# A change to a kernel

A Trainium2 kernel in raw Bass. Each change is traced through the code before it is run; then its result is given, and at the end why.

## The inputs

From the reference program:

~~~python
D_MODEL = 1024
BATCH = 1
SEQ = 256
DEPTH = 2
HEAD_DIM = 64
ROT_DIM = HEAD_DIM // 4
ROPE_THETA = 500000.0
A_HEADS = D_MODEL // HEAD_DIM
A_KV_HEADS = 4
A_GROUP = A_HEADS // A_KV_HEADS
CMP_BLOCK = 32
CMP_STRIDE = 16
CMP_HID = 256
SLC_BLOCK = 64
N_SEL = 16
NSA_WIN = 512
Q_BLOCK = 128
A_Q = A_HEADS * HEAD_DIM
A_KV = A_KV_HEADS * HEAD_DIM
A_SPLITS = tuple(A_Q + i * A_KV for i in range(7))
A_IN = A_Q + 6 * A_KV + 3 * A_HEADS
B_HEADS = D_MODEL // HEAD_DIM
B_KV_HEADS = 2
B_GROUP = B_HEADS // B_KV_HEADS
SWA_WIN = 128
SWA_BLOCK = 128
B_Q = B_HEADS * HEAD_DIM
B_KV = B_KV_HEADS * HEAD_DIM
D_FF = 2816
N_EXPERTS = 8
TOP_K = 2
D_FF_EXPERT = 3584
MOE_BLOCK = 128
N_A_LAYERS = DEPTH // 2
N_B_LAYERS = DEPTH - N_A_LAYERS
N_DENSE = (DEPTH + 1) // 2
N_MOE = DEPTH // 2
ALPHA = (2 * DEPTH) ** 0.25
BETA = (8 * DEPTH) ** -0.25
LN_EPS = 1e-5
NEG = -1e30
FORCE = 1e9
kernel_name = "yoco_nsa_swa_sink_moe_deepnorm"
_drawn_inputs = setup_inputs
def setup_inputs(seed: int = 0) -> dict:
    key = jax.random.key(seed)
    ks = jax.random.split(key, 20)
    f32 = jnp.float32
    nrm = lambda k, shape, s: jax.random.normal(k, shape, f32) * s
    return {
        "x": nrm(ks[0], (BATCH, SEQ, D_MODEL), 1.0),
        "positions": jnp.arange(SEQ, dtype=jnp.int32)[None, :] + jax.random.randint(ks[1], (BATCH, 1), 0, 4096, dtype=jnp.int32),
        "w_in_a": nrm(ks[2], (N_A_LAYERS, D_MODEL, A_IN), D_MODEL ** -0.5),
        "w_out_a": nrm(ks[3], (N_A_LAYERS, A_Q, D_MODEL), BETA * A_Q ** -0.5),
        "cmp_pos": nrm(ks[4], (N_A_LAYERS, 2, CMP_BLOCK, HEAD_DIM), 0.1),
        "cmp_w1": nrm(ks[5], (N_A_LAYERS, 2, CMP_BLOCK * HEAD_DIM, CMP_HID), (CMP_BLOCK * HEAD_DIM) ** -0.5),
        "cmp_w2": nrm(ks[6], (N_A_LAYERS, 2, CMP_HID, HEAD_DIM), CMP_HID ** -0.5),
        "w_kv_shared": nrm(ks[7], (D_MODEL, 2 * B_KV), D_MODEL ** -0.5),
        "w_q_b": nrm(ks[8], (N_B_LAYERS, D_MODEL, B_Q), D_MODEL ** -0.5),
        "w_out_b": nrm(ks[9], (N_B_LAYERS, B_Q, D_MODEL), BETA * B_Q ** -0.5),
        "sinks_b": nrm(ks[10], (N_B_LAYERS, B_HEADS), 0.5),
        "ln_g": 1.0 + nrm(ks[11], (DEPTH, 2, D_MODEL), 0.02),
        "ln_b": nrm(ks[12], (DEPTH, 2, D_MODEL), 0.02),
        "dense_w_in": nrm(ks[13], (N_DENSE, D_MODEL, 2 * D_FF), D_MODEL ** -0.5),
        "dense_w_out": nrm(ks[14], (N_DENSE, D_FF, D_MODEL), BETA * D_FF ** -0.5),
        "moe_router": nrm(ks[15], (N_MOE, D_MODEL, N_EXPERTS), D_MODEL ** -0.5),
        "moe_w_in": nrm(ks[16], (N_MOE, N_EXPERTS, D_MODEL, 2 * D_FF_EXPERT), D_MODEL ** -0.5),
        "moe_w_out": nrm(ks[17], (N_MOE, N_EXPERTS, D_FF_EXPERT, D_MODEL), BETA * D_FF_EXPERT ** -0.5),
    }
def setup_inputs(seed=0):
    import zlib
    import numpy as np
    out = dict(_drawn_inputs(seed))
    spreads = {}
    factors = {'cmp_pos': 3.519, 'sinks_b': 8.0}
    for name, (base, spread) in spreads.items():
        noise = np.random.default_rng([zlib.crc32(name.encode()), seed]).standard_normal(out[name].shape)
        drawn = base * np.exp(spread * noise) if base else spread * noise
        out[name] = __import__('jax').numpy.asarray(drawn.astype(out[name].dtype))
    for name, factor in factors.items():
        out[name] = (out[name] * factor).astype(out[name].dtype)
    return out
~~~

## The kernel

This version passes the check below. Parts that the changes do not touch are left out, as marked.

~~~python
from contextlib import ExitStack
import concourse.bass as bass
from concourse import mybir
from concourse.bass import ds
F32 = mybir.dt.float32
F32R = mybir.dt.float32r
BF16 = mybir.dt.bfloat16
I32 = mybir.dt.int32
ALU = mybir.AluOpType
ACT = mybir.ActivationFunctionType
X = mybir.AxisListType.X
P = 128
SEQ, D, HD = 256, 1024, 64
NT = SEQ // P
DC = D // P
# ... lines 16 to 21 left out
FF, FFE, NE = 2816, 3584, 8
# ... lines 23 to 26 left out
NEG = -1e30
# ... lines 28 to 49 left out
CAP = 96
GROUPS = CAP // 32
# ... lines 52 to 71 left out
    for pb, tiles in enumerate(order):
# ... lines 73 to 84 left out
JOBS_B = attention_jobs(("110011", "001111"), 1)
# ... lines 86 to 97 left out
STAGED_B, LATE_B = (3, 5), (5, 6)
# ... lines 99 to 106 left out
TURNS = {"cmpkv": 2, "slckv": 1, "winkv": 1, "gate": 1, "q0": 2, "q1": 2, "kv": 1, "qb0": 1, "qb1": 1}
def decoder_kernel(nc, x, positions, w_in_a, w_out_a, cmp_pos, cmp_w1, cmp_w2, w_kv_shared, w_q_b, w_out_b,
                   sinks_b, ln_g, ln_b, dense_w_in, dense_w_out, moe_router, moe_w_in, moe_w_out, out):
    ctx = ExitStack()
    with ctx:
        def sb(name, shape, dt=F32):
            return ctx.enter_context(nc.sbuf_tensor(name, shape, dt))
        def sem(name):
            return ctx.enter_context(nc.semaphore(name))
        ident = sb("ident", [P, P])
# ... lines 117 to 124 left out
        slots = sb("slots", [P, GROUPS, 4, 32])
        order = sb("order", [P, NT, NE])
# ... lines 127 to 131 left out
        ss = sb("ss", [P, NT, ROT])
        rot1 = sb("rot1", [P, 8, ROT])
        rot2 = sb("rot2", [P, 8, ROT])
        posr = sb("posr", [16, 2, P])
# ... lines 136 to 144 stand in the diff
        mx = sb("mx", [P, 4, 4])
        nb = sb("nb", [P, 4, 4])
        sn = sb("sn", [P, 4, 4])
        es = sb("es", [P, 4, 4])
# ... lines 149 to 155 left out
        lg = sb("lg", [P, 8, NT, NE])
        selb = sb("selb", [P, NT, NE], BF16)
        top = sb("top", [P, 12, NT, 1])
        slotx = sb("slotx", [P, NT, GROUPS * NE])
# ... lines 160 to 171 left out
        base = [-(-nc.sbuf_base // 64) * 64]
# ... lines 173 to 184 left out
        wh, whs = place(("wh", [P, SPLITS, UNIT], F32R), ("whs", [P, SPLITS, UNIT], F32))
        wl, wls = place(("wl", [P, SPLITS, UNIT], F32R), ("wls", [P, SPLITS, UNIT], F32))
        h = place(("h", [P, NT, D], F32))
        pre, cmp_l = place(("pre", [P, NT, D], F32), ("cmp_l", [P, 2, CMP_PAIRS, 64], F32R))
# ... lines 189 to 194 stand in the diff
            for x_ in shape:
                n *= x_
            v = (arena if of is None else of)[:, at:at + n]
            names = "abcd"[:len(shape)]
            if len(shape) > 1:
                v = v.rearrange(f"p ({' '.join(names)}) -> p {' '.join(names)}", **dict(zip(names[1:], shape[1:])))
            return v
        qT = room(0, 8, SEQ)
# ... lines 203 to 218 left out
        actTh = room(0, FF // P, SEQ, of=arena_r)
        actTl = room(5632, FF // P, SEQ, of=arena_r)
        silu = room(11264, 2, 512)
        xgT = room(0, DC, CAP)
        xg = room(768, GROUPS, 256)
        act = room(1536, GROUPS, BLOCK)
        actT = room(2880, 2, GROUPS, CHUNKS, 32)
        ysb = room(5568, GROUPS, 256)
# ... lines 227 to 232 stand in the diff
        bank = [ctx.enter_context(nc.psum_tensor(f"bank{i}", [P, 512], F32)) for i in range(8)]
        landed = [sem(f"landed{i}") for i in range(SLOTS)]
        rounded = sem("rounded")
# ... lines 236 to 244 left out
        ln_landed = sem("ln_landed")
        ident_ready = sem("ident_ready")
        consts = sem("consts")
        consts_step = sem("consts_step")
        dve_step = sem("dve_step")
        trig_in = sem("trig_in")
        trig = sem("trig")
        turned = sem("turned")
# ... lines 253 to 283 left out
        std_ready = sem("std_ready")
        h_ready = sem("h_ready")
        silu_ready = sem("silu_ready")
# ... lines 287 to 294 stand in the diff
        sel_ready = sem("sel_ready")
        ranked = sem("ranked")
        plan_ready = sem("plan_ready")
# ... lines 298 to 334 left out
        def start_item(sp, n):
# ... lines 336 to 346 left out
            elif kind in ("out_a", "out_b"):
                for b in range(2):
                    dst = slot[b * HD:(b + 1) * HD, :].rearrange("p (r n) -> p r n", r=4)
                    cols = slice(512 * c, 512 * c + 512)
                    src = out_a[b, :, k, :, cols] if kind == "out_a" else out_b[b, :, 4 * k:4 * k + 4, cols]
                    sp.dma_start(dst, src).then_inc(sig, 16)
            elif kind == "dense_in":
                at = k * FF + 256 * c
                sp.dma_start(slot.rearrange("p (c n) -> p c n", c=DC), d_in[:, :, at:at + 256]).then_inc(sig, 32)
            elif kind == "dense_out":
                sp.dma_start(slot.rearrange("p (c n) -> p c n", c=2), d_out[:, 2 * k:2 * k + 2, :]).then_inc(sig, 32)
            elif kind == "kv":
                sp.dma_start(slot.rearrange("p (c n) -> p c n", c=DC), kv_w).then_inc(sig, 32)
# ... lines 360 to 382 left out
        def moved(eng, n):
            if n >= 0:
                mine = [m for m in range(n + 1) if MOVER[m] == MOVER[n]]
                eng.wait_ge(moved_v if MOVER[n] == "v" else moved_a, len(mine))
# ... lines 387 to 410 left out
        T_JB = first_b[-1] + TURNS["kv"]
        job_b, late_b, T_H3 = number_turns(T_JB, JOBS_B, LATE_B, TURNS["qb1"])
        first_b += late_b
        T_END = T_H3 + 4
# ... lines 415 to 417 left out
        TBANK = [4 + n % 4 if n < first_a[8] else 4 + n % 2 for n in range(T_END)]
# ... lines 419 to 427 left out
        for first, banks, movers in ((T_X, (4, 5, 6, 7), "vvvv"), (T_H1, (4, 5, 6, 7), "aavv"),
                                     (T_H2, (0, 1, 4, 6), "aavv"), (T_H3, (4, 5, 6, 7), "aavv")):
# ... lines 430 to 433 left out
        def _(sp):
# ... lines 435 to 451 left out
            sp.dma_start(sink[:, :], sinks_b[0:1, :].to_broadcast([P, 16])).then_inc(small_landed, 16)
# ... lines 453 to 456 left out
            def expert_item(i, k, expert, first=False):
# ... lines 458 to 466 left out
                elif s == RING + 2:
                    sp.wait_ge(routed, 1)
# ... lines 469 to 505 left out
            for n in range(4):
                sp.wait_ge(h_ready, 12 + n + 1)
                tt, cols = n // 2, slice(512 * (n % 2), 512 * (n % 2) + 512)
                sp.dma_start(out[0, tt * P:tt * P + P, cols], h[:, tt, cols]).then_inc(done, 16)
            sp.wait_ge(done, 16 * 4)
        @block.gpsimd
        def _(pool):
            n = [0]
            def step(ins):
                n[0] += 1
                ins.then_inc(consts_step, 1)
                pool.wait_ge(consts_step, n[0])
# ... lines 518 to 533 left out
            for tt in range(NT):
                part = cmpmask[:, tt, 0:16]
                step(pool.memset(part, 0.0))
                step(pool.affine_select(out=part, in_=part, compare_op=ALU.is_ge, fill=NEG,
                                        base=P * tt - (2 * CMP_STRIDE - 1), pattern=[[-CMP_STRIDE, 16]],
                                        channel_multiplier=1))
            step(pool.memset(seen[:, :], 1.0))
            step(pool.affine_select(out=seen[:, 0:1], in_=seen[:, 0:1], compare_op=ALU.is_ge, fill=0.0,
                                    base=-(2 * CMP_STRIDE - 1), pattern=[[0, 1]], channel_multiplier=1))
# ... lines 543 to 556 stand in the diff
                s = stage[:, j % 2, :].rearrange("p (a g d) -> p a g d", a=2, d=HD)
                pool.wait_ge(staged_a, j + 1)
                pool.tensor_copy(s[:, 1, :, ROT:], s[:, 0, :, ROT:]).then_inc(staged_p, 1)
            for tt in range(NT):
# ... lines 561 to 573 left out
            pool.wait_ge(h_ready, 4)
            pool.memset(zeros, 0.0).then_inc(zeros_ready, 1)
            normalize(JOBS_B, pooled(JOBS_A, len(JOBS_A)))
            pool.wait_ge(h_ready, 12)
            pool.tensor_scalar(pre[:, :, :], h[:, :, :], ALPHA, None, ALU.mult).then_inc(e_added, 1)
# ... lines 579 to 597 left out
        def _(act_e):
            def load_norm(k):
                for part, src in enumerate((ln_g, ln_b)):
                    act_e.dma_start(lnp[:, part, :], src[k // 2, k % 2:k % 2 + 1, :].to_broadcast([P, D]))\
                         .then_inc(ln_landed, 16)
            n_round = [0]
            def split_weights(upto):
                upto = min(upto, N_FIRST)
                for n in range(n_round[0], upto):
# ... lines 607 to 610 left out
                    act_e.activation(wh[:, n % SPLITS, 0:size], slot_of(n)[:, 0:size], ACT.Copy).then_inc(rounded, 1)
                n_round[0] = max(n_round[0], upto)
            def turn_h(first, tt):
                for q in range(2):
                    n = 2 * tt + q
                    act_e.wait_ge(turned, first + n + 1)
                    act_e.activation(hTh[:, 4 * q:4 * q + 4, tt * P:tt * P + P],
                                     bank[TBANK[first + n]][:, :].rearrange("p (c n) -> p c n", c=4), ACT.Copy)\
                         .then_inc(high, 1)
# ... lines 620 to 622 left out
            act_e.activation(wh[:, 0, 0:1024], ring[:, 0, 0:1024], ACT.Copy).then_inc(half_rounded, 1)
            act_e.wait_ge(landed[0], 32)
            act_e.activation(wh[:, 0, 1024:UNIT], ring[:, 0, 1024:UNIT], ACT.Copy).then_inc(rounded, 1)
            n_round[0] = 1
            split_weights(SPLITS)
            act_e.wait_ge(trig_in, 1)
# ... lines 629 to 636 stand in the diff
                kind, _, tt, w = proj[j]
                if j == len(proj) - NT:
                    act_e.wait_ge(late_done, 1 if proj is PROJ_A else 2)
                else:
# ... lines 641 to 643 left out
                if j >= 2:
                    act_e.wait_ge(turned, nturn[j - 2] + TURNS[proj[j - 2][0]])
                if kind == "cmpkv":
                    act_e.activation(s.rearrange("p (g a d) -> p g a d", g=8, a=2)[:, :, 0, :],
                                     src[:, :].rearrange("p (g d) -> p g d", g=8), ACT.Copy).then_inc(staged_a, 1)
# ... lines 649 to 669 left out
            def copy_projection(eng, n, p, t):
                kind, _, tt, _ = p
                eng.wait_ge(turned, n + 1)
                src = bank[TBANK[n]]
                cols = slice(tt * P, tt * P + P)
# ... lines 675 to 680 left out
                elif kind in ("slckv", "winkv"):
                    act_e.activation(kT[:, :, int(kind == "winkv"), cols],
                                     src[:, 0:256].rearrange("p (g n) -> p g n", g=2), ACT.Copy).then_inc(moved_a, 1)
# ... lines 684 to 688 left out
                elif kind == "kv":
                    act_e.activation(kT[:, 0, 0, cols], src[:, 0:P], ACT.Copy).then_inc(moved_a, 1)
# ... lines 691 to 695 left out
            def projections(proj, base, first, last, upto):
                for m in range(upto):
# ... lines 698 to 703 left out
                    if m == 1 and proj is PROJ_A:
                        act_e.wait_ge(cmp_sum, 1)
                        act_e.activation(cmp_h[:, :, :, :], cmp_in, ACT.Copy).then_inc(cmp_high, 1)
# ... lines 707 to 736 left out
            def attention(jobs, base, mbase, of_jobs, n_out, acc_base, swa, along):
                accs = acc_base
                at = ROUND_B if swa else ROUND_A
                def move_turned(i):
                    if LAG <= i < len(jobs) + LAG and MOVER[of_jobs[i - LAG]] == "a":
                        n = of_jobs[i - LAG]
                        m = mains(jobs, i - LAG)
                        act_e.wait_ge(turned, n + 1)
                        if m >= TURNED:
                            act_e.wait_ge(summed, mbase + m - TURNED + 1)
                        act_e.activation(pT[:, m % TURNED, :], bank[TBANK[n]][:, :], ACT.Copy).then_inc(moved_a, 1)
                for i in range(len(jobs) + LAG_V + 1):
# ... lines 749 to 757 left out
                    if i < len(jobs):
# ... lines 759 to 763 left out
                        else:
                            if i > LAG:
                                act_e.wait_ge(turned, of_jobs[i - LAG - 1] + 1)
# ... lines 767 to 778 left out
                    if i > LAG_V:
                        _, pb, _, tt, _, _, _, _, closes = jobs[i - LAG_V - 1]
                        if closes:
                            act_e.wait_ge(summed, mbase + mains(jobs, i - LAG_V))
                            act_e.activation(hTh[:, 4 * pb:4 * pb + 4, tt * P:tt * P + P],
                                             bank[6 + tt][:, :].rearrange("p (r n) -> p r n", r=4),
                                             ACT.Copy).then_inc(heads_high, 1)
                            accs += 1
            def preload(b, tt, half):
                act_e.activation(bank[b][:, :], h[:, tt, 512 * half:512 * half + 512], ACT.Copy, scale=ALPHA)\
                     .then_inc(preloaded, 1)
            def move_low(first, k):
                for q in range(2):
                    act_e.wait_ge(lowered, 2 * k + q + 1)
# ... lines 793 to 807 stand in the diff
                    turn_h(first, 1)
                    load_norm(k + 1)
            attention(JOBS_A, 0, 0, job_a, AT["out_a"], 0, False, along_a)
# ... lines 811 to 844 left out
            act_e.wait_ge(gap_ready, 1)
            act_e.activation(top[:, 5, :, :], top[:, 4, :, :], ACT.Exp).then_inc(gap_exp, 1)
# ... lines 847 to 860 left out
            def base(tt, j):
                act_e.activation(bank[4 * tt + j][:, 0:256], pre[:, tt, 256 * j:256 * j + 256], ACT.Copy).then_inc(preloaded, 1)
            def expert_step(i, last=False):
# ... lines 864 to 884 left out
                else:
                    act_e.activation(ysb[:, 0:2, :], bank[6][:, :].rearrange("p (s n) -> p s n", s=2), ACT.Copy)
                    act_e.activation(ysb[:, 2, :], bank[7][:, 0:256], ACT.Copy).then_inc(e_y, 1)
# ... lines 888 to 892 left out
        def _(pe):
# ... lines 894 to 904 left out
            def turn(n, sources):
# ... lines 906 to 910 left out
                for src in sources:
                    rows = src.shape[0]
# ... lines 913 to 915 left out
            def turn_h(first):
                for n in range(4):
                    tt, q = n // 2, n % 2
                    pe.wait_ge(x_landed[tt], 16)
                    turn(first + n, [h[:, tt, (4 * q + c) * P:(4 * q + c + 1) * P] for c in range(4)])
            def keep_warm(b, n):
                for _ in range(n):
                    pe.matmul(bank[b][:, :].rearrange("p (k n) -> p k n", n=P), identb[:, :],
                              identb[:, :].rearrange("p (k n) -> p k n", k=1).to_broadcast([P, 4, P]), start=True, stop=True)
# ... lines 925 to 1053 left out
            def attention(jobs, base, mbase, of_jobs, acc_base, n_out, along, late, late_at, mix_at, first):
                for i in range(len(jobs) + LAG_V):
# ... lines 1056 to 1107 left out
                    if LAG <= i < len(jobs) + LAG:
                        j = i - LAG
                        if by_pool(jobs[j]):
                            pe.wait_ge(normed, (0 if jobs is JOBS_A else pooled(JOBS_A, len(JOBS_A))) + pooled(jobs, j + 1))
                        else:
                            pe.wait_ge(normed_v, base - (0 if jobs is JOBS_A else pooled(JOBS_A, len(JOBS_A)))
# ... lines 1114 to 1171 left out
            def next_h(k, first, tt):
                for n in range(2 * tt, 2 * tt + 2):
                    pe.wait_ge(h_ready, 4 * k + n + 1)
# ... lines 1175 to 1178 left out
                    for c in range(4):
                        ins = pe.matmul(bank[TBANK[first + n]][:, c * P:c * P + P],
                                        h[:, tt, (4 * q + c) * P:(4 * q + c + 1) * P], ident[:, :], is_transpose=True,
                                        start=(c == 0), stop=(c == 3), skip_group_check=True)
                    ins.then_inc(turned, 1)
            def lower_h(k, first):
                pe.wait_ge(nident_ready, 1)
                for q in range(2):
                    pe.wait_ge(high, 4 * (k + 1) + q + 1)
                    pe.matmul(bank[TBANK[first + q]][:, :].rearrange("p (c n) -> p c n", c=4), nident[:, :],
# ... lines 1189 to 1206 stand in the diff
            mix_out(AT["out_a"], 4)
            next_h(0, T_H1, 0)
            keep_warm(7, 1)
            lower_h(0, T_H1)
            keep_warm(7, 7)
            next_h(0, T_H1, 1)
            keep_warm(3, 2)
            for c in range(N_DENSE):
                if c >= 2:
                    pe.wait_ge(act_ready, c - 1)
                for gu in range(2):
# ... lines 1218 to 1220 left out
                    for j in range(2):
                        if c == 0 and gu == 0 and j == 0:
# ... lines 1223 to 1228 left out
                            for k in range(DC):
# ... lines 1230 to 1232 left out
                                pe.matmul(bank[0][:, 0:256], wts[0][:, k, 0:P], hTl[:, k, :], start=False, stop=(k == DC - 1),
                                          skip_group_check=True)
# ... lines 1235 to 1282 left out
            moved(pe, T_JB - 1)
            moved(pe, T_JB - 2)
            attention(JOBS_B, len(JOBS_A), mains(JOBS_A, len(JOBS_A)), job_b, 4, AT["out_b"], along_b, late_b_turn, LATE_B, MIX_B, T_B)
# ... lines 1286 to 1296 stand in the diff
            pe.matmul(bank[7][:, NE:2 * NE], onesb[:, :], selb[:, 0, :], start=True, stop=False)
            pe.matmul(bank[7][:, NE:2 * NE], earlier[:, :], selb[:, 1, :], start=False, stop=True)
            pe.matmul(bank[7][:, 2 * NE:3 * NE], onesb[:, :], selb[:, 0, :], start=True, stop=False)
            pe.matmul(bank[7][:, 2 * NE:3 * NE], onesb[:, :], selb[:, 1, :], start=False, stop=True)\
              .then_inc(ranked, 1)
            def gather():
                pe.wait_ge(e_pick, 1)
                rows = h[:, :, :].rearrange("p t (q c) -> p t c q", c=DC)
# ... lines 1305 to 1321 left out
            def put_back():
                for tt in range(NT):
                    for s in range(GROUPS):
# ... lines 1325 to 1328 left out
                        for j in range(4):
                            if s == 0:
                                pe.wait_ge(preloaded, 8 + 4 * tt + j + 1)
                            rows = slice(32 * j, 32 * j + 32)
# ... lines 1333 to 1382 left out
        def _(dve):
            n_step = [0]
            def step(ins):
                n_step[0] += 1
                ins.then_inc(dve_step, 1)
                dve.wait_ge(dve_step, n_step[0])
            n_split = [0]
            def split_weights(upto):
                upto = min(upto, N_FIRST)
                for n in range(n_split[0], upto):
                    dve.wait_ge(rounded, n + 1)
                    size = size_of(n)
                    dve.tensor_tensor(wl[:, n % SPLITS, 0:size], slot_of(n)[:, 0:size],
                                      wh[:, n % SPLITS, 0:size].bitcast(F32), ALU.subtract).then_inc(split, 1)
                n_split[0] = max(n_split[0], upto)
            def low_half(n, half):
                dve.wait_ge(rounded, n + 1)
                cols = slice(1024 * half, 1024 * half + 1024)
# ... lines 1401 to 1405 left out
            def turn_h(first):
                for n in range(4):
                    tt, q = n // 2, n % 2
                    n_high[0] += 1
                    if MOVER[first + n] == "a":
                        continue
                    dve.wait_ge(high, n_high[0])
                    there = (slice(None), slice(4 * q, 4 * q + 4), slice(tt * P, tt * P + P))
                    dve.tensor_tensor(hTl[there], bank[TBANK[first + n]][:, :].rearrange("p (c n) -> p c n", c=4),
                                      hTh[there].bitcast(F32), ALU.subtract).then_inc(moved_v, 1)
# ... lines 1416 to 1425 left out
            dve.wait_ge(consts, 2)
# ... lines 1427 to 1435 left out
            step(dve.tensor_scalar(r, turns, -1.0, None, ALU.mult))
            step(dve.tensor_tensor(r, turns, r, ALU.max))
            dve.tensor_scalar(r, r, -1.0, 1.5707963267948966, ALU.mult, ALU.add).then_inc(trig_in, 1)
            dve.wait_ge(trig, 2)
            dve.tensor_copy(cc[:, :, 8:16], cc[:, :, 0:8])
            step(dve.tensor_scalar(ss[:, :, 8:16], ss[:, :, 0:8], -1.0, None, ALU.mult))
            dve.wait_ge(post, 1)
# ... lines 1443 to 1451 stand in the diff
                s = ss[:, tt, :].rearrange("p (a n) -> p a n", a=1).to_broadcast(wide)
                dve.tensor_tensor(rot1[:, 0:heads, :], src, c, ALU.mult)
                step(dve.tensor_tensor(rot2[:, 0:heads, :], src, s, ALU.mult))
                dve.tensor_tensor(dst[..., 0:8], rot1_of(dst, heads, 0), rot2_of(dst, heads, 8), ALU.add)
                return dve.tensor_tensor(dst[..., 8:16], rot1_of(dst, heads, 8), rot2_of(dst, heads, 0), ALU.add)
# ... lines 1457 to 1462 left out
            def stage_part(j, proj, base, nturn):
# ... lines 1464 to 1469 left out
                if j >= 2:
                    dve.wait_ge(turned, nturn[j - 2] + TURNS[proj[j - 2][0]])
# ... lines 1472 to 1489 left out
            def take_turned(j, proj, first):
                kind, _, tt, _ = proj[j]
                cols = slice(tt * P, tt * P + P)
                for t, n in enumerate(turns_of(proj, first, j)):
                    if MOVER[n] == "a":
                        continue
                    dve.wait_ge(turned, n + 1)
# ... lines 1497 to 1549 left out
            def along_a(i):
                if i == 1:
                    dve.wait_ge(cmp_clear, 1)
                    dve.wait_ge(turned, T_HID + 1)
# ... lines 1554 to 1559 left out
                if i == 3:
                    dve.wait_ge(kc_ready, 1)
                    for q in range(4):
                        rows = slice(32 * q, 32 * q + 32)
# ... lines 1564 to 1577 left out
            def attention(jobs, base, mbase, of_jobs, n_out, swa, heads, along):
                at = SPLIT_B if swa else SPLIT_A
                for i in range(len(jobs) + LAG_V + 1):
                    if i in at:
                        split_weights(n_out + (1 if swa else 2) + at.index(i))
                    if i < len(jobs):
# ... lines 1584 to 1587 left out
                        if kind == "cmp":
# ... lines 1589 to 1591 left out
                            dve.tensor_tensor(ex[i % (LAG + 1)].rearrange("p (k n) -> p k n", n=w), sc,
                                              mxc[:, tt, :].rearrange("p (k n) -> p k n", n=1).to_broadcast([P, 16, w]),
                                              ALU.subtract).then_inc(shifted, 1)
# ... lines 1595 to 1600 left out
                        else:
                            dve.tensor_reduce(nb[:, m, 0:512 // w], sc, X, ALU.max, negate=True).then_inc(shifted, 1)
                    if 1 <= i <= len(jobs):
# ... lines 1604 to 1606 left out
                        if kind == "cmp":
# ... lines 1608 to 1613 left out
                            dve.tensor_tensor(e, e, sumc[:, tt, :].rearrange("p (k n) -> p k n", n=1).to_broadcast([P, 16, w]),
                                              ALU.mult).then_inc(normed_v, 1)
                        else:
# ... lines 1617 to 1628 left out
                            else:
                                step(ins)
                                e = ex[(i - 1) % (LAG + 1)].rearrange("p (k n) -> p k n", n=w)
                                dve.tensor_tensor(e, e, rg[:, r8, 0:n4].rearrange("p (k n) -> p k n", n=1)
                                                  .to_broadcast([P, n4, w]), ALU.mult).then_inc(normed_v, 1)
                    if LAG <= i < len(jobs) + LAG and MOVER[of_jobs[i - LAG]] == "v":
# ... lines 1635 to 1637 left out
                        dve.wait_ge(turned, n + 1)
                        if kind == "cmp":
                            dve.tensor_copy(pcT[tt].rearrange("p g n -> p (g n)"), bank[TBANK[n]][:, :]).then_inc(moved_v, 1)
                        else:
                            if m >= TURNED:
                                dve.wait_ge(summed, mbase + m - TURNED + 1)
                            dve.tensor_copy(pT[:, m % TURNED, :], bank[TBANK[n]][:, :]).then_inc(moved_v, 1)
# ... lines 1645 to 1650 left out
                    if i > LAG_V and jobs[i - LAG_V - 1][8]:
# ... lines 1652 to 1655 left out
                        dve.tensor_tensor(hTl[there], bank[6 + tt][:, :].rearrange("p (r n) -> p r n", r=4),
                                          hTh[there].bitcast(F32), ALU.subtract).then_inc(heads_out, 1)
            def chained(ins):
                n_step[0] += 1
                ins.then_inc(dve_step, 1)
            def add_mix(b, tt, half):
                cols = slice(512 * half, 512 * half + 512)
# ... lines 1663 to 1665 left out
            def center(tt, sums):
                dve.wait_ge(dve_step, n_step[0])
                step(dve.bn_aggr(mv[:, tt, :], stats[:, tt, 0:len(sums), :].rearrange("p a b -> p (a b)")))
                dve.tensor_scalar(std[:, tt, 1:2], mv[:, tt, 1:2], LN_EPS, None, ALU.add).then_inc(var_ready, 1)
                for at, src in sums:
                    cols = slice(at, at + src.shape[1])
                    chained(dve.scalar_tensor_tensor(out=pre[:, tt, cols], in0=src, scalar=mv[:, tt, 0:1],
                                                     in1=lnp[:, 0, cols], op0=ALU.subtract, op1=ALU.mult))
            def scale(k, tt):
                dve.wait_ge(std_ready, NT * k + tt + 1)
                step(dve.reciprocal(std[:, tt, 1:2], std[:, tt, 0:1]))
                for q in range(2):
                    cols = slice(512 * q, 512 * q + 512)
                    dve.scalar_tensor_tensor(out=h[:, tt, cols], in0=pre[:, tt, cols], scalar=std[:, tt, 1:2],
                                             in1=lnp[:, 1, cols], op0=ALU.mult, op1=ALU.add).then_inc(h_ready, 1)
            def norm(k, banks, mixes, after, first, whole):
                split_weights(after + 2)
                dve.wait_ge(ln_landed, 32 * (k + 1))
                for tt in range(NT):
                    sums = []
                    for half in range(2):
# ... lines 1687 to 1695 left out
                        if half in whole:
                            chained(dve.bn_stats(stats[:, tt, half, :], bank[b][:, :]))
                            sums.append((512 * half, bank[b][:, :]))
                        else:
                            add_mix(b, tt, half)
# ... lines 1701 to 1707 stand in the diff
            for c in range(N_DENSE + 1):
                if c < N_DENSE:
                    n = AT["dense_in"] + 2 * c + 1
                    split_weights(n + SPLITS)
                    dve.wait_ge(silu_ready, c + 1)
                    dve.wait_ge(used, n + 1)
                    dve.tensor_tensor(silu[:, c % 2, :], silu[:, c % 2, :], bank[2 * (c % 2) + 1][:, :], ALU.mult)\
                       .then_inc(act_ready, 1)
                if c >= 1:
                    dve.wait_ge(act_high, c)
                    there = (slice(None), slice(2 * c - 2, 2 * c), slice(None))
                    dve.tensor_tensor(actTl[there], silu[:, (c - 1) % 2, :].rearrange("p (a n) -> p a n", a=2),
                                      actTh[there].bitcast(F32), ALU.subtract).then_inc(act_low, 1)
# ... lines 1721 to 1726 left out
            norm(2, ((0, 1), (2, 3)), 5, AT["out_b"] + 3, T_H3, (1,))
            def build_pick():
                for tt in range(NT):
# ... lines 1730 to 1763 stand in the diff
                                          op0=ALU.is_gt, op1=ALU.add))
            dve.tensor_scalar(turns_i[:, :], cnt[:, 1:2], float(NE), float(NE - 1), ALU.mult, ALU.add)\
               .then_inc(plan_ready, 1)
            for r in range(1, GROUPS):
                step(dve.tensor_scalar(best if r == 1 else tmp, at_rank, float(r * CAP), float(NE * CAP - CAP), ALU.is_gt, ALU.mult))
            step(dve.tensor_tensor(best, best, tmp, ALU.add))
            step(dve.tensor_tensor(best, best, at_rank, ALU.add))
# ... lines 1771 to 1776 left out
            dve.tensor_copy(xgT[:, 4:8, :], bank[3][:, 0:4 * CAP].rearrange("p (c n) -> p c n", c=4)).then_inc(e_x, 1)
# ... lines 1778 to 1810 left out
            def sum_rows():
                dve.wait_ge(e_added, 1)
                for tt in range(NT):
                    dve.wait_ge(found, 32 * tt + 32)
                    for nth in range(2):
                        for half in range(2):
                            cols = slice(512 * half, 512 * half + 512)
                            if nth:
                                dve.wait_ge(summed_rows, 4 * tt + half + 1)
                            dve.scalar_tensor_tensor(out=pre[:, tt, cols], in0=h[:, nth, cols], scalar=there_g[:, nth, tt, :],
                                                     in1=pre[:, tt, cols], op0=ALU.mult, op1=ALU.add).then_inc(summed_rows, 1)
            def expert_step(i, last=False):
# ... lines 1823 to 1832 left out
                if last:
                    expert_used(dve, i, PER_EXPERT - 1)
                    dve.wait_ge(y_stored, 64 * i + 1)
                    dve.tensor_scalar(ysb[:, 2, :], bank[7][:, 0:256], gate_slot[:, 2:3], None, ALU.mult).then_inc(e_scaled_2, 1)
# ... lines 1837 to 1871 left out
~~~

## The check

Each version is built for the chip and then run in the instruction-level simulator with its race detector on. The run must end, and the outputs must be finite and agree with the reference within bounds. A version can fail by a data race, a semaphore race, a deadlock, NaN or inf, wrong values, a read of memory that it has not written, or a refusal by the build. The simulator fills memory that was never written with NaN and refuses most reads of bytes that still belong to an earlier tile.

## Change 1, to the kernel above

~~~diff
--- before.py
+++ after.py
@@ -136,9 +136,8 @@
         posT = sb("posT", [P, 2, 16])
         w2 = sb("w2", [P, 2, 2, 2, HD])
         router = sb("router", [P, DC, NE])
-        routerhl = sb("routerhl", [P, DC, 2, NE], F32R)
-        router0 = sb("router0", [P, DC, 2, NE], F32R)
-        routerh, routerl = routerhl[:, :, 0, :], routerhl[:, :, 1, :]
+        router32 = sb("router32", [P, DC, 32])
+        quads = sb("quads", [P, NE])
         sink = sb("sink", [P, 16])
         nsink = sb("nsink", [P, 16])
         gates = sb("gates", [P, NT, 48])
@@ -189,6 +188,7 @@
         lnp, cmp_h = place(("lnp", [P, 2, D], F32), ("cmp_h", [P, 2, CMP_PAIRS, 64], F32R))
         hTh, slot9 = place(("hTh", [P, DC, SEQ], F32R), ("slot9", [P, UNIT], F32))
         hTl = place(("hTl", [P, DC, SEQ], F32R))
+        hTf = slot9[:, :].rearrange("p (c n) -> p c n", c=DC)
         arena, arena_r = place(("arena", [P, 12800], F32), ("arena_r", [P, 12800], F32R))
         def room(at, *shape, of=None):
             n = 1
@@ -227,6 +227,7 @@
         pick = room(6336, NT, CAP)
         put = room(6528, NT, GROUPS, P)
         putT = room(7296, GROUPS, NT, P)
+        parts = room(4928, NT, P)
         zeros = room(12288, 512)
         slot_at = [ring[:, s, :] for s in range(RING)] + [room(8192, UNIT), room(10240, UNIT), slot9[:, :]]
         slot_at += [t[:, n, :] for t in (whs, wls) for n in range(SPLITS)]
@@ -287,8 +288,12 @@
         act_ready = sem("act_ready")
         act_high = sem("act_high")
         act_low = sem("act_low")
-        router_high = sem("router_high")
-        router_low = sem("router_low")
+        router_wide = sem("router_wide")
+        h_turned_a = sem("h_turned_a")
+        h_turned_v = sem("h_turned_v")
+        tile_routed = sem("tile_routed")
+        parts_a = sem("parts_a")
+        parts_v = sem("parts_v")
         routed = sem("routed")
         gap_ready = sem("gap_ready")
         gap_exp = sem("gap_exp")
@@ -543,14 +548,18 @@
             step(pool.memset(onesb[:, :], 1.0))
             step(pool.affine_select(out=earlier[:, :], in_=onesb[:, :], compare_op=ALU.is_ge, fill=0.0, base=-1,
                                     pattern=[[1, P]], channel_multiplier=-1))
-            step(pool.iota(slots[:, :, :, :], [[32, GROUPS], [0, 4], [1, 32]], base=0, channel_multiplier=0,
+            step(pool.iota(slots[:, :, :, :], [[32, GROUPS], [0, 4], [1, 32]], base=1, channel_multiplier=0,
                            allow_small_or_imprecise_dtypes=True))
             step(pool.iota(order[:, :, :], [[0, NT], [-1, NE]], base=NE, channel_multiplier=0,
                            allow_small_or_imprecise_dtypes=True))
+            step(pool.tensor_scalar(order[:, :, :], order[:, :, :], 1.0 / (2 * NE), None, ALU.mult))
+            step(pool.tensor_copy(quads[:, :], ident[:, 0:NE]))
+            for j in range(1, 4):
+                step(pool.tensor_tensor(quads[:, :], quads[:, :], ident[:, 32 * j:32 * j + NE], ALU.add))
             step(pool.iota(first_row[:, :, :], [[0, NT], [CAP, NE]], base=-1, channel_multiplier=0,
                            allow_small_or_imprecise_dtypes=True))
             pool.memset(cmp_in[:, :, :, :], 0.0).then_inc(consts, 1)
-            pool.memset(router0[:, :, 1, :].bitcast(F32), 0.0).then_inc(consts, 1)
+            pool.memset(router32[:, :, :], 0.0).then_inc(consts, 1)
             pool.wait_ge(cmp_low, 1)
             pool.memset(cmp_room, 0.0).then_inc(cmp_clear, 1)
             def copy_unturned(j):
@@ -629,8 +638,8 @@
             act_e.activation(ss[:, :, 0:8], ang[:, 1, :, :], ACT.Sin).then_inc(trig, 1)
             act_e.activation(cc[:, :, 0:8], ang[:, 2, :, :], ACT.Sin).then_inc(trig, 1)
             act_e.wait_ge(small_landed, 16 * 6)
-            act_e.activation(router0[:, :, 0, :], router[:, :, :], ACT.Copy)
-            act_e.activation(routerh, router[:, :, :], ACT.Copy).then_inc(router_high, 1)
+            act_e.wait_ge(consts, 2)
+            act_e.activation(router32[:, :, 0:NE], router[:, :, :], ACT.Copy).then_inc(router_wide, 1)
             act_e.wait_ge(ident_ready, 1)
             act_e.activation(nident[:, :], ident[:, :], ACT.Copy, scale=-1.0).then_inc(nident_ready, 1)
             def stage_part(j, proj, base, nturn, last):
@@ -793,15 +802,28 @@
                     act_e.activation(hTl[:, 4 * q:4 * q + 4, 0:P],
                                      bank[TBANK[first + q]][:, :].rearrange("p (c n) -> p c n", c=4), ACT.Copy)\
                          .then_inc(moved_a, 1)
+            def turn_part(q, tt):
+                act_e.wait_ge(turned, T_H3 + 2 * tt + q + 1)
+                act_e.activation(hTf[:, 4 * q:4 * q + 4, tt * P:tt * P + P],
+                                 bank[TBANK[T_H3 + 2 * tt + q]][:, :].rearrange("p (c n) -> p c n", c=4), ACT.Copy)\
+                     .then_inc(h_turned_a, 1)
             def norm_part(k, first):
                 def root(tt):
                     act_e.wait_ge(var_ready, NT * k + tt + 1)
                     act_e.activation(std[:, tt, 0:1], std[:, tt, 1:2], ACT.Sqrt).then_inc(std_ready, 1)
                 root(0)
-                if k < 3:
+                if k < 2:
                     turn_h(first, 0)
+                elif k == 2:
+                    for q in range(2):
+                        turn_part(q, 0)
                 root(1)
-                if k < 3:
+                if k == 2:
+                    act_e.wait_ge(tile_routed, 1)
+                    act_e.activation(parts[:, 0, :], bank[0][:, 0:P], ACT.Copy).then_inc(parts_a, 1)
+                    turn_part(0, 1)
+                    load_norm(k + 1)
+                elif k < 2:
                     move_low(first, k)
                     if k:
                         split_weights((AT["q_b"], N_FIRST)[k - 1] + 2)
@@ -1189,18 +1211,25 @@
                               hTh[:, 4 * q:4 * q + 4, 0:P], start=False, stop=True, skip_group_check=True)\
                       .then_inc(lowered, 1)
             def route(tt):
-                pe.wait_ge(router_low, 1)
+                pe.wait_ge(router_wide, 1)
                 for c in range(DC):
-                    if c % 4 == 0:
-                        moved(pe, T_H3 + 2 * tt + c // 4)
-                    cols = slice(tt * P, tt * P + P)
-                    for src, rows in ((routerhl, hTh), (router0, hTl)):
-                        ins = pe.matmul(bank[0][:, tt * P:tt * P + P].rearrange("p (m a) -> p m a", a=2 * NE), rows[:, c, cols],
-                                        src[:, c, :, :].rearrange("p (m a) n -> p m (a n)", m=1).to_broadcast([P, 8, 2 * NE]),
-                                        start=(tt == 0 and c == 0 and src is routerhl), stop=(c == DC - 1 and src is router0),
-                                        skip_group_check=True)
-                if tt == NT - 1:
-                    ins.then_inc(routed, 1)
+                    if c == 0:
+                        pe.wait_ge(h_turned_a, 2 * tt + 1)
+                    elif c == 4 and tt:
+                        pe.wait_ge(h_turned_v, 1)
+                    elif c == 4:
+                        pe.wait_ge(h_turned_a, 2)
+                    j = c % 4
+                    ins = pe.matmul(bank[0][32 * j:32 * j + 32, tt * P:tt * P + P], router32[:, c, :],
+                                    hTf[:, c, tt * P:tt * P + P], start=(tt == 0 and c < 4), stop=(c >= 4),
+                                    skip_group_check=True)
+                ins.then_inc(tile_routed, 1)
+            def add_parts():
+                for tt in range(NT):
+                    pe.wait_ge((parts_a, parts_v)[tt], 1)
+                    ins = pe.matmul(bank[4][:, tt * NE:tt * NE + NE], parts[:, tt, :], quads[:, :], start=True, stop=True,
+                                    skip_group_check=True)
+                ins.then_inc(routed, 1)
             moved(pe, T_HID - 1)
             moved(pe, T_HID - 2)
             attention(JOBS_A, 0, 0, job_a, 0, AT["out_a"], along_a, late_a_turn, LATE_A, MIX_A, T_JA)
@@ -1286,11 +1315,12 @@
             mix_out(AT["out_b"], 8)
             next_h(2, T_H3, 0)
             keep_warm(7, 1)
-            lower_h(2, T_H3)
             route(0)
             next_h(2, T_H3, 1)
             keep_warm(2, 3)
             route(1)
+            keep_warm(2, 1)
+            add_parts()
             keep_warm(2, 13)
             pe.wait_ge(sel_ready, 1)
             pe.matmul(bank[7][:, 0:NE], earlier[:, :], selb[:, 0, :], start=True, stop=True)
@@ -1443,9 +1473,6 @@
             dve.tensor_copy(posT[:, :, :], bank[1][:, 0:32].rearrange("p (v j) -> p v j", v=2)).then_inc(post_moved, 1)
             dve.wait_ge(small_landed, 16 * 6)
             step(dve.tensor_scalar(nsink[:, :], sink[:, :], -1.0, None, ALU.mult))
-            dve.wait_ge(router_high, 1)
-            dve.tensor_tensor(routerl, router[:, :, :], routerh.bitcast(F32), ALU.subtract)\
-               .then_inc(router_low, 1)
             def rotate(src, dst, tt, heads):
                 wide = [P, heads, ROT]
                 c = cc[:, tt, :].rearrange("p (a n) -> p a n", a=1).to_broadcast(wide)
@@ -1701,7 +1728,8 @@
                             sums.append((512 * half, pre[:, tt, 512 * half:512 * half + 512]))
                     center(tt, sums)
                     scale(k, tt)
-                turn_h(first)
+                if k < 2:
+                    turn_h(first)
             attention(JOBS_A, 0, 0, job_a, AT["out_a"], False, 0, along_a)
             split_weights(AT["out_a"] + 4)
             norm(0, ((0, 1), (2, 3)), 0, AT["out_a"] + 3, T_H1, (1,))
@@ -1730,34 +1758,48 @@
                     ins = dve.tensor_scalar(pick[:, tt, :].rearrange("p (s n) -> p s n", s=GROUPS), slots[:, :, 0, :],
                                             slotx[:, tt, 0:1], None, ALU.is_equal)
                 ins.then_inc(e_pick, 1)
-            parts = bank[0][:, 0:2 * P].rearrange("p (t m a e) -> p t m a e", t=NT, a=2, e=NE)[:, :, 0, :, :]
-            best, pick1, rest, pick2, sel, gw, tmp, at_rank = (lg[:, k, :, :] for k in range(8))
-            logits = gw
+            dve.wait_ge(turned, T_H3 + 4)
+            dve.tensor_copy(hTf[:, 4:8, P:2 * P], bank[TBANK[T_H3 + 3]][:, :].rearrange("p (c n) -> p c n", c=4))\
+               .then_inc(h_turned_v, 1)
+            dve.wait_ge(tile_routed, 2)
+            dve.tensor_copy(parts[:, 1, :], bank[0][:, P:2 * P]).then_inc(parts_v, 1)
+            best, pick1, rest, pick2, sel, gw, tmp, highest = (lg[:, k, :, :] for k in range(8))
+            logits = bank[4][:, 0:NT * NE].rearrange("p (t e) -> p t e", t=NT)
+            at_rank = slotx[:, :, 0:NE]
             wide = [P, NT, NE]
-            m1, x1, m2, x2 = (top[:, k, :, :] for k in range(4))
             gap, egap, g1, g2, den = (top[:, k, :, :] for k in range(4, 9))
+            tiles = range(NT)
             dve.wait_ge(routed, 1)
-            step(dve.tensor_copy(tmp, parts[:, :, 1, :]))
-            step(dve.tensor_tensor(logits, parts[:, :, 0, :], tmp, ALU.add))
-            def pick_largest(values, m, x_, onehot):
-                step(dve.tensor_reduce(m, values, X, ALU.max))
-                step(dve.tensor_tensor(best, values, m.to_broadcast(wide), ALU.is_equal))
-                step(dve.tensor_tensor(best, best, order[:, :, :], ALU.mult))
-                step(dve.tensor_reduce(x_, best, X, ALU.max))
-                step(dve.tensor_tensor(onehot, best, x_.to_broadcast(wide), ALU.is_equal))
-            pick_largest(logits, m1, x1, pick1)
-            step(dve.scalar_tensor_tensor(out=rest, in0=pick1, scalar=NEG, in1=logits, op0=ALU.mult, op1=ALU.add))
-            pick_largest(rest, m2, x2, pick2)
-            dve.tensor_tensor(gap, m2, m1, ALU.subtract).then_inc(gap_ready, 1)
-            step(dve.tensor_tensor(sel, pick1, pick2, ALU.add))
-            dve.tensor_copy(selb[:, :, :], sel).then_inc(sel_ready, 1)
+            for tt in tiles:
+                chained(dve.max(highest[:, tt, :], logits[:, tt, :]))
+            dve.wait_ge(dve_step, n_step[0])
+            for tt in tiles:
+                chained(dve.scalar_tensor_tensor(out=tmp[:, tt, :], in0=logits[:, tt, :], scalar=highest[:, tt, 1:2],
+                                                 in1=order[:, tt, :], op0=ALU.is_ge, op1=ALU.mult))
+            dve.wait_ge(dve_step, n_step[0])
+            for tt in tiles:
+                chained(dve.scalar_tensor_tensor(out=best[:, tt, :], in0=logits[:, tt, :], scalar=highest[:, tt, 1:2],
+                                                 in1=tmp[:, tt, :], op0=ALU.is_gt, op1=ALU.add))
+            dve.wait_ge(dve_step, n_step[0])
+            for tt in tiles:
+                chained(dve.max(gw[:, tt, :], best[:, tt, :]))
+            dve.wait_ge(dve_step, n_step[0])
+            for tt in tiles:
+                ins = dve.tensor_scalar(selb[:, tt, :], best[:, tt, :], gw[:, tt, 1:2], None, ALU.is_ge)
+            ins.then_inc(sel_ready, 1)
+            for tt in tiles:
+                chained(dve.tensor_scalar(sel[:, tt, :], best[:, tt, :], gw[:, tt, 1:2], None, ALU.is_ge))
+            for tt in tiles:
+                chained(dve.tensor_scalar(pick1[:, tt, :], best[:, tt, :], gw[:, tt, 0:1], None, ALU.is_ge))
+            dve.tensor_tensor(gap, highest[:, :, 1:2], highest[:, :, 0:1], ALU.subtract).then_inc(gap_ready, 1)
+            dve.wait_ge(dve_step, n_step[0])
             dve.wait_ge(ranked, 1)
-            step(dve.tensor_scalar(tmp, bank[7][:, 0:NT * NE].rearrange("p (t e) -> p t e", t=NT), 1.0, None, ALU.add))
-            step(dve.tensor_tensor(at_rank, tmp, sel, ALU.mult))
-            step(dve.tensor_scalar(slotx[:, :, 0:NE], at_rank, -1.0, None, ALU.add))
+            step(dve.scalar_tensor_tensor(out=at_rank, in0=bank[7][:, 0:NT * NE].rearrange("p (t e) -> p t e", t=NT), scalar=1.0,
+                                          in1=sel, op0=ALU.add, op1=ALU.mult))
             build_pick()
+            step(dve.tensor_tensor(pick2, sel, pick1, ALU.subtract))
             for r in range(1, GROUPS):
-                dve.tensor_scalar(slotx[:, :, r * NE:r * NE + NE], at_rank, -1.0 - r * CAP, None, ALU.add)
+                dve.tensor_scalar(slotx[:, :, r * NE:r * NE + NE], at_rank, -1.0 * r * CAP, None, ALU.add)
             step(dve.tensor_reduce(cnt[:, 0:1], bank[7][:, 2 * NE:3 * NE], X, ALU.max))
             step(dve.tensor_scalar(cnt[:, 1:2], cnt[:, 0:1], float(CAP), None, ALU.is_gt))
             step(dve.scalar_tensor_tensor(out=cnt[:, 1:2], in0=cnt[:, 0:1], scalar=2.0 * CAP, in1=cnt[:, 1:2],
~~~

### Trace

1. The diff, in order.
 - Buffers: `routerhl`, `router0` go; `router32` [P,8,32] and `quads` [P,8] come. `hTf` is an fp32 view of `slot9`, which shares bytes with `hTh`. `parts` is arena 4928..5184.
 - Semaphores: `router_high`/`router_low` go; `router_wide`, `h_turned_a`, `h_turned_v`, `tile_routed`, `parts_a`, `parts_v` come.
 - Pool: `slots` base 0→1, `order` scaled by 1/16, `quads` built, `router32` zeroed.
 - ACT: `router32[..., 0:NE]` filled; `turn_part` added; at k=2 `norm_part` loses `turn_h`, `move_low` and `split_weights`, and gets its own `load_norm(k + 1)`.
 - PE: `route` uses four column tiles of bank 0; `add_parts` writes bank 4; `lower_h(2, ...)` goes.
 - DVE: no `turn_h` at k=2; copies of hTf's last quarter and of `parts`; top-2 selection by `dve.max`; `at_rank` moves into `slotx`.

2. `router32`: Pool's memset is the second `consts` increment. ACT executes `wait_ge(consts, 2)`, then writes columns 0..7 and increments `router_wide`; `route` waits for it. Does Pool need ACT before `consts` 2? The printed steps before it wait only for `consts_step`. Columns 8..31 stay zero. This closes.

3. `quads`: copying `ident[:, 0:8]` and adding the slices at 32, 64, 96 gives 1 where p = 32j+e. Each op goes through `step`, whose wait orders the Q7 cores. It ends before `consts` 2, and PE passes `router_wide`, hence `consts` 2, before using it.

4. `hTf`: 8*256 = 2048 fp32 is one UNIT. Could ACT overwrite `hTh` while `mix_out` reads it? `turn_part(0, 0)` waits for `turned` T_H3+1, and that transpose follows `mix_out` on PE, whose matmuls complete in program order. The later slot9 load waits for `routed`, after both routes. Both directions close.

5. Filling hTf. T_H3 uses banks 4, 5, 6, 7. ACT copies quarter 0 of tile 0 from bank 4 (`h_turned_a` 1), quarter 1 from bank 5 (2), and quarter 0 of tile 1 from bank 6 (3). DVE copies bank 7 after `turned` T_H3+4 (`h_turned_v` 1). `route(0)` waits for 1 at c=0 and 2 at c=4; `route(1)` for 3, then `h_turned_v` 1. Every chunk is covered.

6. `route` flags: for tt=0, c=0..3 start quadrants 0..3 of bank 0 and c=4..7 add. The Trainium skill's PSUM page states that the first matmul's clear covers the whole 2 KiB bank on the written quadrants. So for tt=1 without start, c=0..3 overwrite columns 128..255 and c=4..7 add. The four outputs fill partitions 0..127, so no unwritten row is read.

7. Does ACT read bank 0 for `parts[:, 0, :]` while `route(1)` writes that bank? ACT issues the parts copy, then `turn_part(0, 1)`, which makes `h_turned_a` 3. The ACT queue is strict FIFO per the skill, and `route(1)` starts with a wait for 3. So the read comes before the write. DVE's read waits for `tile_routed` 2, and PE then goes to banks 2 and 4. Closed.

8. Bank 4 in `add_parts`: its T_H3 content was read by ACT before `parts_a`, for which PE waits. The second start clears bits, not the data of the first eight columns. Bank 2 under `keep_warm(2, 1)` was last read by `norm` for tile 0, before `h_ready` 11. The arena range of `parts` ends before `ysb` at 5568; nothing printed is live there.

9. Selection. `order` is 0.5 down to 1/16. Second place scores `order` and first place 1+`order`. With logits (3,2,2,...) the scores are 1.5, 7/16, 6/16, so `gw[1]` is 7/16 and the lower index wins. With first and second tied, both score `order` and the lower index is pick1. `dve.max` gets eight values and gives eight. Only one tensor input is in PSUM each time. A `dve_step` wait stands between each group and its reader; `pick2` waits on `step` after `sel` and `pick1`.

10. Ranks: `at_rank` is (rank+1)*sel as before, and slotx drops its -1 as `slots` gains 1, so `build_pick` compares alike. Later blocks subtract r*CAP, consistent. Other readers of `slots` are left out.

11. Removed work at k=2: `split_weights` on ACT ran after `root(0)`, which waits for statistics of the finished out_b product. That product needs its weights split already, so the missing call appears to round nothing new. `moved`, `high` and `lowered` increments for T_H3 go too; the printed waits on them at that point were in `lower_h`, the old `route` and the DVE `turn_h`, all gone. Left-out readers cannot be checked.

12. `load_norm(3)` rewrites all of `lnp`, both parts, by two DMAs from ACT. Who still reads `lnp`? DVE's `scale(2, 1)` issues two ops, q=0 on columns 0..511 and q=1 on columns 512..1023, both with `in1=lnp[:, 1, cols]`, making `h_ready` 11 and 12. What must ACT have passed? The last wait is in `turn_part(0, 1)`: `wait_ge(turned, T_H3 + 2 * tt + q + 1)` = T_H3+3. That is the transpose n=2, gated by `pe.wait_ge(h_ready, 4 * k + n + 1)` = 8+2+1 = 11.

13. Does anything else carry `h_ready` 12 to ACT? `tile_routed` 1 comes from `route(0)`, ahead of `next_h(2, T_H3, 1)` on PE. `std_ready`/`var_ready` for tile 1 precede `scale`. The fourth transpose (h_ready 12, turned T_H3+4) is now awaited by DVE, not by ACT. In the old code `turn_h(first, 1)` looped q=0,1 and its second trip waited for `first + 4`, hence `h_ready` 12, before `load_norm`. That order went with the quarter handed to DVE.

14. So the DMA write of `lnp[:, 1, 512:1024]` and DVE's read in the tile-1, q=1 op are unordered. ACT's FIFO does not help, since the missing edge is from DVE. Lines left out of `next_h` lie after its wait; an h_ready 12 wait for n=2 is not printed. DMA latency may keep the values right, but that is no order.

15. Weighing: routing, selection and bank use close. The fault is the missing edge before `load_norm(3)`, present on every schedule as an unordered pair. The forecast is a data race on `lnp` between the ACT-issued gain/bias load and DVE's last `scale` op of norm 2.

Verdict before the run: it fails with a data race (chance of passing: 8 in 100).

### Result

The version failed with a data race.

~~~text
RaceCondition: Single-core race (core 0)
WRITE(lnp_57) without proper synchronization with prior op READ(lnp_57) which is DVE instruction #453, but this WRITE is only synchronized with DVE instructions through #452. The current op is SDMA packets on HWDGE queue of Activation (qActDynamicHW) engines 0,1,2,3,4,5,6,7,8,9,10,11,12,13,14,15 (#9 on engine 0).
Prior Instruction I-12209 : DVE TensorScalarPtr out=[dt.float32@h_54_set+1536:[[2048, 128], [1, 512]]] in=[dt.float32@pre_55_set+1536:[[2048, 128], [1, 512]], dt.float32@std_set+3:[[4, 128], [1, 1]], dt.float32@lnp_57_set+1536:[[2048, 128], [1, 512]]] op0=AluOpType.mult reverse0=False op1=AluOpType.add reverse1=False apply_transpose=False is_tensor_scalar_addr=False is_scalar_tensor_tensor=True is_tensor_tensor_scan=False negate_second_output=False  update:S[h_ready]++1
Current Instruction I-1810 : ACT DMACopy out=[dt.float32@lnp_57_set+1024:[[2048, 128], [1, 1024]]] in=[dt.float32@in_ln_b_dram_set+3072:[[0, 128], [1, 1024]]] queue=qActDynamicHW mode=Copy oob_is_err=True cce_op=AluOpType.bypass single_packet=False ant_dge_precooked=True  update:S[ln_landed]+=16
~~~

## Trying a fix

Steps 12 to 14 found this. The prior READ, DVE #453, is `scale(2, 1)` with q=1: `lnp` elements 1536 to 2047. The current ACT-queue WRITE is `load_norm(3)` over 1024 to 2047, ordered only through #452. ACT must pass `h_ready` 12 first.

~~~diff
--- before.py
+++ after.py
@@ -823,4 +823,5 @@
                     act_e.activation(parts[:, 0, :], bank[0][:, 0:P], ACT.Copy).then_inc(parts_a, 1)
                     turn_part(0, 1)
+                    act_e.wait_ge(h_ready, 4 * (k + 1))
                     load_norm(k + 1)
                 elif k < 2:
~~~

At k=2 the wait is for `h_ready` 12, the increment of the very op that reads last, so both `lnp` loads follow every reader in norm 2. DVE reaches that increment after `std_ready` for tile 1, which ACT has already given, so no cycle arises. Later `h_ready` increments come from DVE in order. The remaining risk is a second fault hidden behind this one: `parts` in the arena, the new selection, or a left-out reader of a removed signal. Chance of passing: 86 in 100.

The patched version passed the check.

The patched version passed, which confirms the missing edge and shows no second fault in the simulator; it was not run on a chip. The patch cures the fault and keeps the whole change. It orders one thing more than the fault needs: the `ln_g` DMA, whose half of `lnp` was last read before `scale(2, 1)`, now also waits for `h_ready` 12.

## Why change 1 failed

The rule comes from the code's semaphore edges: a DMA that overwrites a buffer must be ordered after the completion of every earlier compute reader on another engine, by a wait on the reader's own increment or on a later one that implies it, directly or through another engine's waits. Before the change, ACT's `turn_h(first, 1)` ran q=0 and q=1, so its second trip waited for `turned` T_H3+4, which carried that order ahead of `load_norm`.

The edge is missing on a chip too. The Trainium skill describes engines as independent processors joined only by semaphores. PE's four transposes of the n=2 quarter and DMA latency may hide the overlap, but nothing guarantees it (not run).

The trace in hindsight. The trace's forecast was right. Steps 12 and 13 decided it, and step 14 named the pair. Step 11's list of printed waits leaves out ACT's wait for `lowered` in `move_low`, which goes at k=2 too, so its conclusion stands. Step 11 rested on left-out lines for the dropped `split_weights` and for other readers of the removed increments; step 10 left other readers of `slots` open, and step 8 judged the arena range by printed lines. The patched version passed, which settles those doubts for the check, as well as the bank 0 handover in step 7 and the selection in step 9.

To carry over. When part of an engine's copy loop moves to another engine, list what its dropped last wait also ordered, such as a DMA issued just after it that overwrites a buffer the producer may still be reading.
